# Gate/up Strassen–Winograd steps reworked to accumulate products in three PSUM banks, with product, operand and prefetch order rescheduled

A Trainium2 kernel in Tile, reviewed for correctness before it was run.

## The reference

~~~python
import math
import jax
import jax.numpy as jnp
from jax import lax
import numpy as np
D_MODEL = 1024
BATCH = 1
SEQ = 1024
DEPTH = 1
CHUNK = 64
Q_BLOCK = 128
ATT_HEADS = 8
HEAD_DIM = 64
ATT_WIDTH = ATT_HEADS * HEAD_DIM
LRU_WIDTH = D_MODEL - ATT_WIDTH
LRU_BLOCKS = 8
LRU_BLOCK_DIM = LRU_WIDTH // LRU_BLOCKS
CONV_WIDTH = 4
LRU_C = 8.0
D_FF = -(-8 * D_MODEL // (3 * 256)) * 256
IN_WIDTH = 3 * ATT_WIDTH + ATT_HEADS + 2 * LRU_WIDTH
NORM_EPS = 1e-6
kernel_name = "hymba_fox_rglru_swiglu_layer"
def rmsnorm(x, g):
    xf = x.astype(jnp.float32)
    y = xf * lax.rsqrt(jnp.mean(xf * xf, axis=-1, keepdims=True) + NORM_EPS)
    return (y * g.astype(jnp.float32)).astype(x.dtype)
def forgetting_attention(q, k, v, cum_logf):
    seq = q.shape[2]
    scale = 1.0 / math.sqrt(HEAD_DIM)
    outs = []
    for start in range(0, seq, Q_BLOCK):
        end = start + Q_BLOCK
        qb = q[:, :, start:end]
        kb = k[:, :, :end]
        vb = v[:, :, :end]
        s = jnp.einsum('bhqd,bhkd->bhqk', qb, kb).astype(jnp.float32) * scale
        s = s + (cum_logf[:, :, start:end, None] - cum_logf[:, :, None, :end])
        mask = jnp.arange(start, end)[:, None] >= jnp.arange(end)[None, :]
        s = jnp.where(mask[None, None], s, -jnp.inf)
        p = jax.nn.softmax(s, axis=-1).astype(vb.dtype)
        outs.append(jnp.einsum('bhqk,bhkd->bhqd', p, vb))
    return jnp.concatenate(outs, axis=2)
def causal_depthwise_conv(x, w, b):
    seq = x.shape[1]
    xp = jnp.pad(x, ((0, 0), (CONV_WIDTH - 1, 0), (0, 0)))
    y = b
    for j in range(CONV_WIDTH):
        y = y + xp[:, j:j + seq] * w[j]
    return y
def _lin_combine(c1, c2):
    a1, b1 = c1
    a2, b2 = c2
    return a1 * a2, a2 * b1 + b2
def rg_lru(x, w_a, b_a, w_x, b_x, lam):
    bsz, seq, ch = x.shape
    xb = x.reshape(bsz, seq, LRU_BLOCKS, LRU_BLOCK_DIM)
    gate_a = jnp.einsum('bsnd,nde->bsne', xb, w_a).reshape(bsz, seq, ch) + b_a
    gate_x = jnp.einsum('bsnd,nde->bsne', xb, w_x).reshape(bsz, seq, ch) + b_x
    r = jax.nn.sigmoid(gate_a.astype(jnp.float32))
    i = jax.nn.sigmoid(gate_x.astype(jnp.float32))
    log_a = -LRU_C * r * jax.nn.softplus(-lam.astype(jnp.float32))
    a = jnp.exp(log_a)
    u = jnp.sqrt(-jnp.expm1(2.0 * log_a)) * (i * x.astype(jnp.float32))
    _, h = lax.associative_scan(_lin_combine, (a, u), axis=1)
    return h.astype(x.dtype)
def setup_inputs(seed: int = 0) -> dict:
    key = jax.random.key(seed)
    ks = jax.random.split(key, 20)
    f32 = jnp.float32
    nrm = lambda k, shape, s: jax.random.normal(k, shape, f32) * s
    x = jax.random.normal(ks[0], (BATCH, SEQ, D_MODEL), f32)
    norm1_g = 1.0 + nrm(ks[1], (DEPTH, D_MODEL), 0.02)
    w_in = nrm(ks[2], (DEPTH, D_MODEL, IN_WIDTH), D_MODEL ** -0.5)
    q_norm_g = 1.0 + nrm(ks[3], (DEPTH, HEAD_DIM), 0.02)
    k_norm_g = 1.0 + nrm(ks[4], (DEPTH, HEAD_DIM), 0.02)
    b_f = 2.0 + nrm(ks[5], (DEPTH, ATT_HEADS), 0.5)
    conv_w = nrm(ks[6], (DEPTH, CONV_WIDTH, LRU_WIDTH), CONV_WIDTH ** -0.5)
    conv_b = nrm(ks[7], (DEPTH, LRU_WIDTH), 0.01)
    w_a = nrm(ks[8], (DEPTH, LRU_BLOCKS, LRU_BLOCK_DIM, LRU_BLOCK_DIM), LRU_BLOCK_DIM ** -0.5)
    b_a = nrm(ks[9], (DEPTH, LRU_WIDTH), 0.01)
    w_x = nrm(ks[10], (DEPTH, LRU_BLOCKS, LRU_BLOCK_DIM, LRU_BLOCK_DIM), LRU_BLOCK_DIM ** -0.5)
    b_x = nrm(ks[11], (DEPTH, LRU_WIDTH), 0.01)
    ac = jax.random.uniform(ks[12], (DEPTH, LRU_WIDTH), f32, 0.9, 0.999)
    a0 = ac ** (1.0 / LRU_C)
    lam = jnp.log(a0) - jnp.log1p(-a0)
    attn_out_g = 1.0 + nrm(ks[13], (DEPTH, ATT_WIDTH), 0.02)
    lru_out_g = 1.0 + nrm(ks[14], (DEPTH, LRU_WIDTH), 0.02)
    w_out = nrm(ks[15], (DEPTH, D_MODEL, D_MODEL), D_MODEL ** -0.5)
    norm2_g = 1.0 + nrm(ks[16], (DEPTH, D_MODEL), 0.02)
    w_gate = nrm(ks[17], (DEPTH, D_MODEL, D_FF), D_MODEL ** -0.5)
    w_up = nrm(ks[18], (DEPTH, D_MODEL, D_FF), D_MODEL ** -0.5)
    w_down = nrm(ks[19], (DEPTH, D_FF, D_MODEL), D_FF ** -0.5)
    return {"x": x, "norm1_g": norm1_g, "w_in": w_in, "q_norm_g": q_norm_g,
            "k_norm_g": k_norm_g, "b_f": b_f, "conv_w": conv_w, "conv_b": conv_b,
            "w_a": w_a, "b_a": b_a, "w_x": w_x, "b_x": b_x, "lam": lam,
            "attn_out_g": attn_out_g, "lru_out_g": lru_out_g, "w_out": w_out,
            "norm2_g": norm2_g, "w_gate": w_gate, "w_up": w_up, "w_down": w_down}
def reference(x, norm1_g, w_in, q_norm_g, k_norm_g, b_f, conv_w, conv_b, w_a, b_a,
              w_x, b_x, lam, attn_out_g, lru_out_g, w_out, norm2_g, w_gate, w_up,
              w_down):
    bsz, seq, _ = x.shape
    split_at = [ATT_WIDTH, 2 * ATT_WIDTH, 3 * ATT_WIDTH, 3 * ATT_WIDTH + ATT_HEADS,
                3 * ATT_WIDTH + ATT_HEADS + LRU_WIDTH]
    for l in range(DEPTH):
        h = rmsnorm(x, norm1_g[l])
        proj = h @ w_in[l]
        q, k, v, f_logit, lru_x, lru_gate = jnp.split(proj, split_at, axis=-1)
        q = rmsnorm(q.reshape(bsz, seq, ATT_HEADS, HEAD_DIM), q_norm_g[l])
        k = rmsnorm(k.reshape(bsz, seq, ATT_HEADS, HEAD_DIM), k_norm_g[l])
        v = v.reshape(bsz, seq, ATT_HEADS, HEAD_DIM)
        q, k, v = (t.transpose(0, 2, 1, 3) for t in (q, k, v))
        log_f = jax.nn.log_sigmoid(f_logit.astype(jnp.float32) + b_f[l].astype(jnp.float32))
        cum_logf = jnp.cumsum(log_f, axis=1).transpose(0, 2, 1)
        att = forgetting_attention(q, k, v, cum_logf)
        att = att.transpose(0, 2, 1, 3).reshape(bsz, seq, ATT_WIDTH)
        xc = causal_depthwise_conv(lru_x, conv_w[l], conv_b[l])
        hr = rg_lru(xc, w_a[l], b_a[l], w_x[l], b_x[l], lam[l])
        rec = hr * jax.nn.gelu(lru_gate)
        mixed = jnp.concatenate([rmsnorm(att, attn_out_g[l]), rmsnorm(rec, lru_out_g[l])], axis=-1)
        x = x + mixed @ w_out[l]
        h2 = rmsnorm(x, norm2_g[l])
        x = x + (jax.nn.silu(h2 @ w_gate[l]) * (h2 @ w_up[l])) @ w_down[l]
    return x
_drawn_inputs = setup_inputs
def setup_inputs(seed=0):
    import zlib
    import numpy as np
    out = dict(_drawn_inputs(seed))
    spreads = {}
    factors = {'q_norm_g': 5.483,
     'k_norm_g': 6.994,
     'b_a': 21.635,
     'b_x': 8.0,
     'attn_out_g': 58.458,
     'lru_out_g': 66.734,
     'norm2_g': 14.359}
    for name, (base, spread) in spreads.items():
        noise = np.random.default_rng([zlib.crc32(name.encode()), seed]).standard_normal(out[name].shape)
        drawn = base * np.exp(spread * noise) if base else spread * noise
        out[name] = jnp.asarray(drawn.astype(out[name].dtype))
    for name, factor in factors.items():
        out[name] = (out[name] * factor).astype(out[name].dtype)
    return out
~~~

## The kernel before

This version passed the check below.

Parts that the change does not touch are left out, as marked.

~~~python
import math
from contextlib import ExitStack
import concourse.bass as bass
import concourse.tile as tile
from concourse import mybir
from concourse.masks import make_identity
from concourse._compat import with_exitstack
F32 = mybir.dt.float32
F32R = mybir.dt.float32r
BF16 = mybir.dt.bfloat16
I32 = mybir.dt.int32
AF = mybir.ActivationFunctionType
ALU = mybir.AluOpType
AX = mybir.AxisListType
PSUM = bass.MemoryType.PSUM
DRAM = bass.MemoryType.DRAM
P = 128
S = 1024
D = 1024
H = 8
HD = 64
AW = 512
FF = 2816
NB = S // P
KC = D // P
NFT = FF // P
EPS = 1e-6
NEG = -1e30
@with_exitstack
def hymba_layer(ctx: ExitStack, tc: tile.TileContext, x, norm1_g, w_in, q_norm_g, k_norm_g, b_f,
# ... lines 31 to 36 left out
    cp = ctx.enter_context(tc.tile_pool(name="cp", bufs=1))
    sl = ctx.enter_context(tc.tile_pool(name="sl", bufs=1))
    dr = ctx.enter_context(tc.tile_pool(name="dr", bufs=1, space=DRAM))
    psp = ctx.enter_context(tc.tile_pool(name="psp", bufs=1, space=PSUM))
    def slot(tag, name, dt=F32, shape=(P, 1024)):
        return sl.tile(list(shape), dt, tag=tag, name=name)
    def big(tag, name, shape=(P, 4, 1024)):
        return sl.tile(list(shape), F32R, tag=tag, name=name)
    BANKS = {"st": 3, "o": 2, "mx": 2, "tr": 1}
    A4, B4 = ("st", "st", "st", "tr"), ("o", "o", "mx", "mx")
    def bank(tag, name):
        return psp.tile([P, 512], F32, tag=tag, name=name, bufs=BANKS[tag])
    cyc = [0]
    def any_bank(name, tags=("st", "st", "st", "o", "o", "mx")):
        cyc[0] += 1
        return bank(tags[cyc[0] % len(tags)], name)
    def split(src, h, l, gain=None):
        if gain is None:
            act.copy(out=h, in_=src)
# ... lines 56 to 81 left out
    ones1 = cp.tile([P, P], F32, name="ones1")
# ... lines 83 to 87 left out
    neghalf = cp.tile([P, 64], F32, name="neghalf")
    pool.memset(neghalf, -0.5)
    ident = cp.tile([P, P], F32, name="ident")
    make_identity(nc, ident)
    identb = cp.tile([P, P], BF16, name="identb")
    mq = cp.tile([P, P], BF16, name="mq")
    mk = cp.tile([P, 2 * P], BF16, name="mk")
    NV = 42
    vrow = slot("q3", "vrow", F32, (NV, P))
    vcol = cp.tile([P, NV], F32, name="vcol")
    bft = cp.tile([P, H], F32, name="bft")
    nlc = cp.tile([P, 4], F32, name="nlc")
    rsR = cp.tile([P, NB], F32, name="rsR")
    rsA = cp.tile([P, NB], F32, name="rsA")
    ss1 = cp.tile([P, NB], F32, name="ss1")
    rs1 = cp.tile([P, NB], F32, name="rs1")
    ss2 = cp.tile([P, NB], F32, name="ss2")
    rs2 = cp.tile([P, NB], F32, name="rs2")
    fz = cp.tile([P, H, NB], F32, name="fz")
# ... lines 107 to 109 left out
    fd = dr.tile([2, H, S], F32, name="fd")
    rd = dr.tile([H, S], F32, name="rd")
    x1d = dr.tile([S, D], F32, name="x1d")
    def small_constants():
# ... lines 114 to 130 left out
        e4 = cp.tile([P, 4], F32, name="e4")
        d4 = cp.tile([P, 4], F32, name="d4")
        p4 = cp.tile([P, 4], F32, name="p4")
# ... lines 134 to 142 left out
    s2t = cp.tile([P, 64], F32, name="s2t")
    nt = cp.tile([P, 2, 16], F32, name="nt")
# ... lines 145 to 181 left out
    VW = 65
    KA, QA, KB, QB = range(4)
    sets = [None, None]
    QM = [None, None]
# ... lines 186 to 213 left out
    def max_steps(h):
        s, qm, kb = sets[h % 2], QM[h % 2], kbs[h % 3]
        nm = cp.tile([P, 16], F32, tag="nm", name=f"nm{h}", bufs=2)
# ... lines 217 to 230 left out
        def rows(half):
            def step():
# ... lines 233 to 236 left out
                mr = cp.tile([4, P], F32R, tag="mr", name=f"mr{h}{half}", bufs=4)
# ... lines 238 to 249 left out
    with tc.tile_pool(name="pp", bufs=1) as pp:
        CH = {"g0": (2056, 256), "g1": (2312, 256), "x0": (1544, 256), "x1": (1800, 256), "k0": (512, 256), "k1": (768, 256),
              "q0": (0, 256), "q1": (256, 256), "v0": (1024, 256), "v1": (1280, 256)}
        ORDER = ["g0", "g1", "x0", "x1", "v0", "v1", "k0", "k1", "q0", "q1"]
        W = {}
        def load_w(c):
            c0, n = CH[c]
            q = []
            for kk in range(4):
# ... lines 259 to 262 left out
                else:
                    raw = pp.tile([P, 2, 264], F32, tag="wr", name=f"wr{c}_{kk}", bufs=3)
# ... lines 265 to 272 left out
                else:
                    h = pp.tile([P, 2, 264], F32R, tag="wh", name=f"wh{c}_{kk}", bufs=6)
                    l = pp.tile([P, 2, 264], F32R, tag="wl", name=f"wl{c}_{kk}", bufs=6)
# ... lines 276 to 320 left out
        G = [slot("s%d" % t, f"G{t}") for t in range(4)]
# ... lines 322 to 342 left out
        sqR = cp.tile([P, S], F32, tag="sqacc", name="sqR")
# ... lines 344 to 373 left out
        def lru(t):
            xc, xss, r, i = xcs[t]
            e = pp.tile([P, S], F32, tag="sq", name=f"e{t}")
# ... lines 377 to 397 left out
        n2lc = cp.tile([P, 4], F32, name="n2lc")
        dve.tensor_scalar(out=n2lc, in0=nlc, scalar1=-2.0, scalar2=None, op0=ALU.mult)
        lnhalf = cp.tile([P, 1], F32, name="lnhalf")
# ... lines 401 to 405 left out
        def evac_qk(c, dst, nm):
            def f(ps, b):
# ... lines 408 to 410 left out
                if b % 4 == 3:
                    o = dst[c][b // 4].rearrange("p b (h d) -> p (b h) d", d=HD)
                    if (nm, c, b) == ("q", 1, 7):
                        sq = cp.tile([P, 16, HD], F32, tag="sqacc", name="sqlast")
                    else:
                        sq = pp.tile([P, 16, HD], F32, tag="sq", name=f"sq{nm}{c}{b}")
                    act.activation(out=sq, in_=o, func=AF.Square)
                    rs = cp.tile([P, 16], F32, tag="rs", name=f"rs{nm}{c}{b}", bufs=2)
# ... lines 419 to 422 left out
        def alloc(dst, c, tag):
            for half in range(2):
                dst[c][half] = slot("%s%d" % (tag, 2 * c + half), f"{tag}n{c}{half}", F32, (P, 4, 256))
        def proj_vkq(c, dst, evac, n=256, mid=None, hooks=(), late=None):
            next_w(c)
            alloc(dst, int(c[1]), c[0])
# ... lines 429 to 442 left out
        def log_f():
            dve.tensor_add(out=fz, in0=fz, in1=bft.unsqueeze(2).broadcast_to([P, H, NB]))
            z = fz.rearrange("p h b -> p (h b)")
            ft_ = cp.tile([P, 64], F32, name="ft_")
            fe = cp.tile([P, 64], F32, name="fe")
            fp = cp.tile([P, 64], F32, name="fp")
# ... lines 449 to 522 left out
    az = az_stack.enter_context(tc.tile_pool(name="az", bufs=1))
    kb2 = az.tile([P, S], F32R, name="kb2")
# ... lines 525 to 527 left out
    for i in range(2):
        vh = az.tile([P, NB + 1, VW], F32R, name=f"vh{i}")
        vl = az.tile([P, NB + 1, VW], F32R, name=f"vl{i}")
# ... lines 531 to 534 left out
    sqA = cp.tile([P, S], F32, tag="sqacc", name="sqA")
    def vprep(h):
        c, cc = h // 4, (h % 4) * HD
        vh, vl = vsets[h % 2]
        for half in range(2):
            src = vn[c][half][:, :, cc:cc + HD]
            h_, l_ = vh[:, half * 4:half * 4 + 4, :HD], vl[:, half * 4:half * 4 + 4, :HD]
            act.copy(out=h_, in_=src)
            pool.tensor_sub(out=l_, in0=src, in1=f32(h_))
    attr = [None] * 4
    dqs = [None] * 4
    nring = [0]
    def att_steps(h):
# ... lines 548 to 553 left out
        def mk_step(half, j):
            jmax = 4 * half + 3
            def scores():
# ... lines 557 to 561 left out
                N = 512 - off
                ps = bank("st", f"st{h}_{half}_{j}")
                diag = j >= 4 * half
                pe.matmul(ps[:, off:], s[:, KA, j * P:(j + 1) * P], s[:, QA, qs:qs + N], start=True, stop=False)
                pe.matmul(ps[:, off:], kb[:67, j * P:(j + 1) * P], s[:67, QB, qs:qs + N], start=False, stop=not diag)
                if diag:
                    pe.matmul(ps[:, off:m0 + P], identb, mk[:, 2 * P - (m0 + P - off):], start=False, stop=True)
                pt = az.tile([P, 512], F32, tag="pt", name=f"pt{h}_{half}_{j}", bufs=3)
                i = nring[0] % 4
                nring[0] += 1
                ph, pl = ringh[:, i, :], ringl[:, i, :]
                act.activation(out=pt[:, off:], in_=ps[:, off:], func=AF.Exp)
                if nring[0] % 2:
                    act.copy(out=ph[:, off:], in_=pt[:, off:])
                else:
                    dve.tensor_copy(out=ph[:, off:], in_=pt[:, off:])
                dve.tensor_sub(out=pl[:, off:], in0=pt[:, off:], in1=f32(ph[:, off:]))
                state[half, j] = (off, ph, pl)
            def pv():
# ... lines 581 to 583 left out
                ot = state[half]
                for m, (a, r) in enumerate(((vhf, ph), (vlf, ph), (vhf, pl))):
                    pe.matmul(ot[:, off:], a[:, j * VW:j * VW + P], r[:, off:], start=(j == 0 and m == 0), stop=(j == jmax and m == 2))
                if j == jmax:
                    if o == 0 and half == 0:
                        attr[p] = az.tile([P, S], F32, tag="attr", name=f"attr{p}")
                        dqs[p] = cp.tile([P, 4, 4], F32, tag="dq", name=f"dq{p}", bufs=2)
                    oe = az.tile([VW, 512], F32, tag="oe", name=f"oe{h}{half}", bufs=2)
                    act.copy(out=oe, in_=ot[:VW, :])
                    if h == 7:
                        finish_half(half, oe)
# ... lines 595 to 599 left out
    def finish_pair(p):
# ... lines 601 to 603 left out
        attl[p] = slot("k%d" % p, f"attl{p}", F32R)
        pool.tensor_mul(out=a, in0=a, in1=rb)
        split(a, atth[p], attl[p], gain=col(Ag + p))
        if p == 0:
            act.activation(out=sqA, in_=a, func=AF.Square)
        else:
            act.activation(out=rb, in_=a, func=AF.Square)
            pool.tensor_add(out=sqA, in0=sqA, in1=rb)
    def spread(p, heads):
        o0, o1 = heads[0], heads[-1] + 1
# ... lines 614 to 616 left out
        rb = az.tile([P, S], F32, tag="rb", name=f"rb{p}")
# ... lines 618 to 620 left out
    def finish_6():
        rb = spread(3, (0,))
        pool.tensor_mul(out=attr[3][:HD, :], in0=attr[3][:HD, :], in1=rb[:HD, :])
    def finish_half(half, oe):
        if atth[3] is None:
            atth[3] = slot("q3", "atth3", F32R)
            attl[3] = slot("k3", "attl3", F32R)
        ps = bank("mx", f"den{half}")
        for j in range(4):
            pe.matmul(ps[:, j:j + 1], oe[HD:VW, j * P:(j + 1) * P], ones1[HD:VW, 0:1], start=True, stop=True)
        rc = dqs[3][:, 2 + half, :]
        dve.reciprocal(out=rc, in_=ps[:, :4])
        ps = bank("mx", f"rec{half}")
        for j in range(4):
            pe.matmul(ps[:HD, j * P:(j + 1) * P], rc[:, j:j + 1].broadcast_to([P, HD]), ident, start=True, stop=True)
        a = attr[3]
        dve.tensor_mul(out=a[HD:, hs(half)], in0=oe[:HD, :], in1=ps[:HD, :])
        rb = az.tile([P, S], F32, tag="rb", name=f"rbl{half}")
        split(a[:, hs(half)], atth[3][:, hs(half)], attl[3][:, hs(half)], gain=col(Ag + 3))
        act.activation(out=rb[:, 512:], in_=a[:, hs(half)], func=AF.Square)
        dve.tensor_add(out=sqA[:, hs(half)], in0=sqA[:, hs(half)], in1=rb[:, 512:])
    wr_tile = [None, None]
    def fill_load(c4):
        t = big("hF", f"worec{c4}", (P, 2, 4, 256))
        for k2 in (0, 2):
            raw = az.tile([P, 2, 256], F32, tag="wor", name=f"wor{c4}{k2}", bufs=2)
            sp.dma_start(out=raw, in_=w_out[0, (4 + k2) * P:(6 + k2) * P, c4 * 256:(c4 + 1) * 256].rearrange("(k p) c -> p k c", p=P))
            split(raw, t[:, 0, k2:k2 + 2, :], t[:, 1, k2:k2 + 2, :])
        wr_tile[0] = t
    def fill_unit(c4, b):
        cs = slice(c4 * 256, (c4 + 1) * 256)
        xp = az.tile([P, 256], F32, tag="xp", name=f"xp{c4}{b}", bufs=2)
# ... lines 653 to 655 left out
        for kc in range(4):
            ah, al = rech[kc][:, b * P:(b + 1) * P], recl[kc][:, b * P:(b + 1) * P]
            for a, r in ((ah, t[:, 0, kc, :]), (al, t[:, 0, kc, :]), (ah, t[:, 1, kc, :])):
                pe.matmul(ps[:, :256], a, r, start=(n == 0), stop=(n == 11))
                n += 1
        dve.scalar_tensor_tensor(out=xp, in0=ps[:, :256], scalar=rsR[:, b:b + 1], in1=xp, op0=ALU.mult, op1=ALU.add)
        sp.dma_start(out=x1d[b * P:(b + 1) * P, cs], in_=xp)
    fills = []
    for c4 in range(4):
        fills.append(lambda c4=c4: fill_load(c4))
        fills += [lambda c4=c4, b=b: fill_unit(c4, b) for b in range(NB)]
    FILL = (4, 8, 4, 6, 6, 1, 3, 9)
    LAG = (3, 3, 2, 3, 2, 3, 3, 2)
    RATE = (9, 12, 10, 10, 8, 9, 9, 12)
    VP = (1, 3, 10, 6, 5, 6, 6, 1)
    FIN = (3, 11, 10, 11, 8, 7, 3, 2)
    woa = []
    def load_wa(kc, half):
# ... lines 674 to 678 left out
        raw = az.tile([P, 512], F32, tag="wor", name=f"woa{kc}{half}", bufs=2)
        sp.dma_start(out=raw, in_=w_out[0, kc * P:(kc + 1) * P, hs(half)])
        split(raw, h[:, hs(half)], l[:, hs(half)])
    vprep(0)
    pend = []
    for h in range(H):
        extra = []
        if h % 2 == 0 and h + 2 < H:
            extra.append(lambda: prep(h // 2 + 1))
        if h + 2 < H:
            extra.append(lambda: load_max(h + 2))
        if h + 1 < H:
            extra += max_steps(h + 1)
            extra.insert(VP[h], lambda: vprep(h + 1))
        if h >= 2 and h % 2 == 0:
            extra.insert(FIN[h], lambda: finish_pair(h // 2 - 1))
        if h == 7:
            extra += [lambda kc=kc, half=half: load_wa(kc, half) for kc in range(4) for half in range(2)]
            extra.insert(3, finish_6)
        steps = att_steps(h)
        ne = nf = 0
        for i, (sc, pv) in enumerate(steps):
            sc()
            pend.append(pv)
            if len(pend) > LAG[h]:
                pend.pop(0)()
            while ne < len(extra) and (ne + 1) * RATE[h] <= (i + 1) * len(extra):
                extra[ne]()
                ne += 1
            while fills and nf * len(steps) < (i + 1) * FILL[h]:
                fills.pop(0)()
                nf += 1
        if h + 2 < H:
            load_rest(h + 2)
        if h == 6:
            while fills:
                fills.pop(0)()
            x1b = [sl.tile([P, 2, 1024], F32, tag=t, name="x1" + t) for t in ("hB", "hF")]
# ... lines 717 to 721 left out
    def mm_out(groups):
        for kc in range(4):
            wh, wl = woa[kc]
            for ps, b, half in groups:
                bh, bl = atth[kc][:, b * P:(b + 1) * P], attl[kc][:, b * P:(b + 1) * P]
                for m, (a, r) in enumerate(((bh, wh), (bl, wh), (bh, wl))):
                    pe.matmul(ps, a, r[:, hs(half)], start=(kc == 0 and m == 0), stop=(kc == 3 and m == 2))
    az_stack.close()
    NPR = NFT // 2
    gz = ctx.enter_context(tc.tile_pool(name="gz", bufs=1))
    def slots4(t, nm):
        q = [slot("%s%d" % (t, i), f"{nm}{i}", F32R, (P, 2, 512)) for i in range(4)]
        return q[:2], q[2:]
    def half_pair(ta, tb, nm):
        return tuple((t[:, :2], t[:, 2:]) for t in (big(ta, nm + ta, (P, 4, 512)), big(tb, nm + tb, (P, 4, 512))))
    def one_big(t, nm):
        t = big(t, nm, (P, 8, 512))
        return (t[:, 0:2], t[:, 2:4]), (t[:, 4:6], t[:, 6:8])
    def chunk(t, k):
        return t[k // 2][:, k % 2, :]
    B11 = one_big("hC", "B11")
    B21 = half_pair("hD", "hE", "B21")
    B12 = slots4("s", "B12")
    B22 = slots4("r", "B22")
    B = {(0, 0): B11, (0, 1): B12, (1, 0): B21, (1, 1): B22}
    raws = {}
    def load_raw(nm, n):
        src = w_gate if nm == "g" else w_up
        for j in range(2):
            raw = slot("v%d" % (2 * (nm == "u") + j), f"{nm}raw{n}{j}", F32, (P, 4, 256))
            sp.dma_start(out=raw, in_=src[0, j * 512:(j + 1) * 512, n * 256:(n + 1) * 256].rearrange("(k p) c -> p k c", p=P))
            raws[nm, j] = raw
    def blk(nm, i, j):
        return raws[nm, j][:, :, i * P:(i + 1) * P]
    def op_tiles(name):
        return (gz.tile([P, 4, P], F32R, tag="ah", name=name + "h", bufs=7),
                gz.tile([P, 4, P], F32R, tag="al", name=name + "l", bufs=7))
    def make_op(src, name):
        h, l = op_tiles(name)
        split(src, h, l)
        return h, l
    gd = dr.tile([NFT, P, S], F32, name="gd")
    gts = {}
    def g_tiles(n):
        gts[n] = [slot("x%d" % (2 * (n % 2) + i), f"g{n}{i}") for i in range(2)]
    def spill(n, i):
        f, g = 2 * n + i, gts[n][i]
        sp.dma_start(out=gd[f], in_=g)
        if f < ND:
            s3 = tz.tile([P, 512], F32, tag="s3", name=f"s3_{f}", bufs=2)
            dve.tensor_sub(out=s3, in0=g[:, :512], in1=g[:, 512:])
            sp.dma_start(out=sd[f], in_=s3)
    def product(ps, ops, bb, first, last):
        ah, al = ops
        m = 0
        for k in range(4):
            for a, b in ((ah, bb[0]), (ah, bb[1]), (al, bb[0])):
                pe.matmul(ps, a[:, k, :], chunk(b, k), start=first and m == 0, stop=last and m == 11)
                m += 1
    def classic(nm, i, half, ops):
        ps = any_bank(f"c{nm}{i}{half}", A4)
        for j in range(2):
            product(ps, ops[nm, i, j], B[j, half], j == 0, j == 1)
        g = gts[0][i][:, hs(half)]
        if nm == "g":
            act.activation(out=g, in_=ps, func=AF.Silu)
        else:
            dve.tensor_mul(out=g, in0=g, in1=ps)
    ops0 = {}
    def classic_ops(i):
        for nm in "gu":
            for j in range(2):
                ops0[nm, i, j] = make_op(blk(nm, i, j), f"c{nm}{i}{j}")
    with tc.tile_pool(name="nz", bufs=1) as nz:
        g2 = nz.tile([P, D], F32, name="g2")
        sp.dma_start(out=g2, in_=norm2_g[0:1, :].broadcast_to([P, D]))
        for b in range(4, NB):
            sp.dma_start(out=x1[b], in_=x1d[b * P:(b + 1) * P, :])
        x2d = dr.tile([S, D], F32, name="x2d")
        def norm2_block(b):
            xn = nz.tile([P, D], F32, tag="xn", name=f"x2n{b}", bufs=1)
            act.activation(out=xn, in_=x1[b], func=AF.Square, accum_out=ss2[:, b:b + 1])
            rstd(rs2[:, b:b + 1], ss2[:, b:b + 1], D, neghalf[:, 0:1])
            dve.scalar_tensor_tensor(out=xn, in0=x1[b], scalar=rs2[:, b:b + 1], in1=g2, op0=ALU.mult, op1=ALU.mult)
            ts = slice((b % 4) * P, (b % 4 + 1) * P)
            for kg in range(4):
                ps = any_bank(f"t2{b}{kg}", A4)
                for j in range(2):
                    kc = kg * 2 + j
                    pe.transpose(ps[:, j * P:(j + 1) * P], xn[:, kc * P:(kc + 1) * P], ident)
                h, l = (t[kg % 2][:, :, ts] for t in B[kg // 2, b // 4])
                split(ps[:, :256].rearrange("p (k t) -> p k t", k=2), h, l)
        for b0, nb in ((0, 2), (2, 1), (3, 1), (4, 1), (5, 1), (6, 1), (7, 1)):
            groups = [(any_bank(f"wa{b}{half}", B4), b, half) for b in range(b0, b0 + nb) for half in range(2)]
            mm_out(groups)
            if b0 in (0, 3):
                sumsq_to_rstd(sqA, rsA, AW, bank("tr", f"ssA{b0}"), *((0, 4) if b0 == 0 else (4, 8)))
            for ps, b, half in groups:
                dve.scalar_tensor_tensor(out=x1[b][:, hs(half)], in0=ps, scalar=rsA[:, b:b + 1], in1=x1[b][:, hs(half)], op0=ALU.mult, op1=ALU.add)
            for b in range(b0, b0 + nb):
                sp.dma_start(out=x2d[b * P:(b + 1) * P, :], in_=x1[b])
            for b in ((0, 1) if b0 == 2 else (b0 - 1,) if b0 else ()):
                norm2_block(b)
            if b0 == 5:
                load_raw("g", 0)
                load_raw("u", 0)
            if b0 == 6:
                classic_ops(0)
        g_tiles(0)
        seq = ("o1 g00 N7 ta0 g10 rw tb0 ta1 g11 tb1 ta2 g01 tb2 ta3 mk0 u00 tb3 mk1 u01 mk2 u10 sp0 mk3 mk4 u11 mk5 sp1 "
               "mk6").split()
        i7 = seq.index("N7")
        for q in seq[:i7]:
            classic_ops(1) if q == "o1" else classic(q[0], int(q[1]), int(q[2]), ops0)
        norm2_block(7)
    tz = ctx.enter_context(tc.tile_pool(name="tz", bufs=1))
    def temp(name):
        return tz.tile([P, 512], F32, tag="sf", name=name, bufs=4)
    ND = NFT // 2
    TD = {"T1": 0, "T3": 1, "T4": 2, "T2": 3}
    td = dr.tile([ND, P, 4, 512], F32, name="td")
    sd = dr.tile([ND, P, 512], F32, name="sd")
    wds = {}
    def load_wd(f):
        wds[f] = wd = tz.tile([P, 4, 512], F32, tag="wd", name=f"wd{f}", bufs=1)
        for i in range(2):
            rows = slice((ND * i + f) * P, (ND * i + f + 1) * P)
            sp.dma_start(out=wd[:, 2 * i:2 * i + 2, :], in_=w_down[0, rows, :].rearrange("p (j c) -> p j c", j=2))
    def sum_wd(f, m):
        wd = wds[f]
        o, a, b = ((0, 1, 0), (1, 3, 1), (3, 3, 0), (2, 2, 3))[m]
        dve.tensor_sub(out=wd[:, o, :], in0=wd[:, a, :], in1=wd[:, b, :])
        if m == 3:
            sp.dma_start(out=td[f], in_=wd)
    T1 = slots4("q", "T1")
    T2 = slots4("k", "T2")
    T3 = one_big("hA", "T3")
    T4 = half_pair("hB", "hF", "T4")
    def ck(t, k):
        return chunk(t[0], k), chunk(t[1], k)
    tsum = {}
    def t_sums(k):
        if k % 2 == 0:
            t = tz.tile([P, 4, 512], F32, tag="wd", name=f"ts{k}", bufs=1)
            u = [t[:, i, :] for i in range(4)]
        else:
            u = [temp(f"ts{k}{i}") for i in range(4)]
        for i, blk_ in enumerate((B11, B12, B21, B22)):
            h, l = ck(blk_, k)
            dve.tensor_add(out=u[i], in0=f32(h), in1=f32(l))
        for o, x_, y_ in ((0, 1, 0), (1, 3, 1), (3, 3, 0), (2, 2, 3)):
            dve.tensor_sub(out=u[o], in0=u[x_], in1=u[y_])
        tsum[k] = u
    def t_split(k):
        for i, t in ((3, T2), (0, T1), (1, T3), (2, T4)):
            split(tsum[k][i], *ck(t, k))
    class Step:
        def __init__(self, nm, n):
            self.nm, self.n, self.ops, self.S = nm, n, {}, None
        def sums(self):
            def s4(x):
                return x.rearrange("p (k c) -> p k c", k=4)
            nm, n = self.nm, self.n
            s1, s2, s3, s4_ = (s4(temp(f"S{i}{nm}{n}")) for i in range(1, 5))
            pool.tensor_add(out=s1, in0=blk(nm, 1, 0), in1=blk(nm, 1, 1))
            pool.tensor_sub(out=s2, in0=s1, in1=blk(nm, 0, 0))
            pool.tensor_sub(out=s4_, in0=blk(nm, 0, 1), in1=s2)
            pool.tensor_sub(out=s3, in0=blk(nm, 0, 0), in1=blk(nm, 1, 0))
            self.S = s1, s2, s3, s4_
        def make(self, i):
            nm = self.nm
            if i == 0:
                self.sums()
            src = (lambda: blk(nm, 0, 0), lambda: blk(nm, 0, 1), lambda: self.S[1], lambda: self.S[0],
                   lambda: self.S[3], lambda: self.S[2], lambda: blk(nm, 1, 1))[i]()
            self.ops[i] = make_op(src, f"a{nm}{self.n}{i}")
        def run(self, after):
            nm, n = self.nm, self.n
            up = nm == "u"
            banks = B4 if up else A4
            tp, tu = (slot("s%d" % (2 * up + i), f"pu{nm}{n}{i}") for i in range(2))
            p1, p5, u1, u2 = tp[:, :512], tp[:, 512:], tu[:, :512], tu[:, 512:]
            if not up:
                g_tiles(n)
            G = {(i, j): gts[n][i][:, hs(j)] for i in range(2) for j in range(2)}
            def result(i, j, x, y, tmp):
                g = G[i, j]
                if up:
                    dve.tensor_add(out=tmp, in0=x, in1=y)
                    dve.tensor_mul(out=g, in0=g, in1=tmp)
                else:
                    dve.tensor_add(out=g, in0=x, in1=y)
                    act.activation(out=g, in_=g, func=AF.Silu)
            for i in range(7):
                ps = any_bank(f"P{nm}{n}{i}", banks)
                product(ps, self.ops[i], (B11, B21, T2, T1, B22, T3, T4)[i], True, True)
                if i == 0:
                    act.copy(out=p1, in_=ps)
                elif i == 1:
                    result(0, 0, p1, ps, u2)
                elif i == 2:
                    dve.tensor_add(out=u1, in0=p1, in1=ps)
                elif i == 3:
                    act.copy(out=p5, in_=ps)
                    pool.tensor_add(out=p1, in0=u1, in1=p5)
                elif i == 4:
                    result(0, 1, p1, ps, p1)
                    if up:
                        spill(n, 0)
                elif i == 5:
                    dve.tensor_add(out=u2, in0=u1, in1=ps)
                    result(1, 1, u2, p5, p5)
                else:
                    result(1, 0, u2, ps, u2)
                    if up:
                        spill(n, 1)
                after(i)
    for q in seq[i7 + 1:]:
        if q == "o1":
            classic_ops(1)
        elif q[0] in "gu":
            classic(q[0], int(q[1]), int(q[2]), ops0)
        elif q == "rw":
            load_raw("g", 1)
            load_raw("u", 1)
            steps = [Step(nm, n) for n in range(1, NPR) for nm in "gu"]
        elif q[:2] == "mk":
            steps[0].make(int(q[2]))
        else:
            {"ta": t_sums, "tb": t_split, "sp": lambda i: spill(0, i)}[q[:2]](int(q[2]))
    UNITS = {"hA": 8, "hC": 8, "hB": 4, "hD": 4, "hE": 4, "hF": 4}
    raw = {}
    held = {}
    def places(*tags):
        r = []
        for t in tags:
            n = UNITS.get(t, 2)
            u = slot(t, "d" + t, F32, (P, n, 512))
            r += [(u, i) for i in range(n)]
        return r
    def at(pl, b):
        u, m = pl[b]
        return u[:, m, :]
    def load_d(nm, k0, pl):
        held[nm, k0] = pl
        i, j = int(nm[1]) - 1, int(nm[-1]) - 1
        while pl:
            u, m0 = pl[0]
            m = 1
            while m < min(4, len(pl)) and pl[m][0] is u and pl[m][1] == m0 + m:
                m += 1
            if nm in TD:
                src = td[k0:k0 + m, :, TD[nm], :].rearrange("f p c -> p f c")
            elif nm == "S3":
                src = sd[k0:k0 + m].rearrange("f p t -> p f t")
            elif nm[0] == "A":
                f0 = ND * j + k0
                src = gd[f0:f0 + m, :, hs(i)].rearrange("f p t -> p f t")
            else:
                f0 = ND * i + k0
                src = w_down[0, f0 * P:(f0 + m) * P, hs(j)].rearrange("(f p) c -> p f c", p=P)
# ... lines 983 to 987 left out
    PRODUCTS = (("P1", "A11", "B11"), ("P2", "A12", "B21"), ("P7", "S3", "T3"), ("P5", "S1", "T1"), ("P6", "S2", "T2"),
                ("P3", "S4", "B22"), ("P4", "A22", "T4"))
    dsteps = [(nm, a_, b_, k) for nm, a_, b_ in PRODUCTS for k in range(ND)]
    SUMS = {"S1": ("add", "A21", "A22", "A21"), "S2": ("sub", "A21", "A11", "A21"), "S4": ("sub", "A12", "A21", "A12")}
    sum_d, src_d, ops_d = {}, {}, {}
    def sum_of(nm, k):
        if nm not in SUMS:
            return raw[nm, k]
        if (nm, k) not in sum_d:
            op, x_, y_, to = SUMS[nm]
            u = raw[to, k]
            (dve.tensor_add if op == "add" else dve.tensor_sub)(out=u, in0=raw[x_, k], in1=raw[y_, k])
            sum_d[nm, k] = u
        return sum_d[nm, k]
# ... lines 1002 to 1005 left out
    def operand(n, i):
        if n < len(dsteps):
            h, l = (t.rearrange("p k c -> p (k c)") for t in op_tiles(f"d{n}{i}"))
            split(src_d[n][i], h, l)
            ops_d[n, i] = h, l
    x2t = {}
# ... lines 1012 to 1015 left out
    def write(i, j, b, src):
        sp.dma_start(out=out[0, (4 * i + b) * P:(4 * i + b + 1) * P, hs(j)], in_=src)
    last = {}
    def end_step(i):
        if i == 0:
            load_d("A11", 0, places("v2", "v3"))
            load_d("B11", 0, places("v0", "v1"))
            load_d("A11", 4, places("x3"))
            load_d("B11", 4, places("x2"))
            for n in range(3):
                source(n)
        elif i == 1:
            load_d("A11", 6, places("hE"))
            load_d("B11", 6, places("hD"))
        elif i == 2:
            last["k0"] = places("k0")
            load_d("A11", 10, last["k0"][:1])
            load_d("B11", 10, last["k0"][1:])
            load_d("B21", 0, places("hC"))
        elif i == 3:
            load_d("A12", 0, places("k1", "k2", "k3", "q0"))
        elif i == 4:
            load_d("A12", 8, places("q1"))
            load_d("B21", 8, places("q2"))
        elif i == 5:
            load_d("S3", 0, places("r0", "r1", "r2", "r3"))
        if i < 6:
            operand(i // 2, i % 2)
    for k, st in enumerate(steps):
        def after(i):
            f, m = divmod(7 * k + i - 4, 12)
            if 0 <= f < ND:
                if m == 0:
                    load_wd(f)
                elif 7 <= m < 11:
                    sum_wd(f, m - 7)
            if k + 1 < len(steps):
                steps[k + 1].make(i)
            else:
                end_step(i)
        if st.n + 1 < NPR:
            load_raw(st.nm, st.n + 1)
        st.run(after)
    sq2 = cp.tile([P, 2, 512], F32, tag="sqacc", name="sq2")
    hf = places("hF")
    hb = places("hB")
    q3 = places("q3")
    four = hf[1:] + [(sq2, 0)]
    load_d("A12", 10, q3[:1])
    load_d("B21", 10, q3[1:])
    load_x2(0, 0, four)
    load_d("S3", 8, places("x1"))
    load_d("S3", 10, hf[:1])
    load_d("A21", 0, places("hA"))
    load_d("A22", 0, places("s0", "s1", "s2", "s3"))
    load_d("A21", 8, places("x0"))
    load_d("A21", 10, hb[3:])
    load_d("A22", 8, hb[:3])
    NEXT = {("P1", 3): (("T3", 0, "B11", 0),), ("P1", 5): (("T3", 4, "B11", 4),), ("P1", 8): (("T3", 6, "B11", 6),),
            ("P1", 10): (("T3", 10, "B11", 10),),
            ("P2", 7): (("T1", 0, "B21", 0),), ("P2", 9): (("T1", 8, "B21", 8),), ("P2", 10): (("T1", 10, "B21", 10),),
            ("P7", 7): (("T2", 0, "S3", 0),), ("P7", 9): (("T2", 8, "S3", 8),), ("P7", 10): (("T2", 10, "S3", 10),),
            ("P5", 0): (("B22", 0, "T3", 0), ("B22", 4, "T3", 4), ("B22", 6, "T3", 6), ("B22", 10, None, 0)),
            ("P6", 0): (("T4", 0, "T1", 0), ("T4", 8, "T1", 8), ("T4", 10, "T1", 10))}
    set0, set1 = A4, B4
    BANK = {"P1": set0, "P3": set0}
    AHEAD = 2
    acc = {}
    val = {}
    def add(x_, b, y_):
        dve.tensor_add(out=at(x_, b), in0=at(x_, b), in1=at(y_, b))
    for n, (nm, a_, b_, pos) in enumerate(dsteps):
        begin, end = pos == 0, pos == ND - 1
        if begin:
            acc[nm] = [bank(t, f"{nm}{b}") for b, t in enumerate(BANK.get(nm, set1))]
        source(n + AHEAD + 1)
        if n + AHEAD > 2:
            for i in range(2):
                operand(n + AHEAD, i)
        for to, k0, of, m0 in NEXT.get((nm, pos), ()):
            load_d(to, k0, held[of, m0] if of else [(sq2, 1)])
        if nm == "P7":
            if pos == 4:
                val["q"] = four
                for b in range(4):
                    act.copy(out=at(four, b), in_=acc["P1"][b])
        if nm == "P5" and 2 <= pos < 6:
            sum_of("S2", pos - 2)
        if nm == "P6" and 7 <= pos < 11:
            b = pos - 7
            if b == 0:
                val["a"] = places("hE")
            dve.tensor_add(out=at(val["a"], b), in0=at(val["b"], b), in1=acc["P1"][b])
            add(val["b"], b, val["q"])
        if nm == "P3":
            if pos < 4:
                add(val["a"], pos, val["p6"])
            if pos == 4:
                load_x2(1, 1, places("k1", "k2"))
            if pos == 8:
                pl = places("hA")
                load_x2(0, 1, pl[:4])
                load_x2(1, 0, pl[4:])
            if pos in (9, 10):
                for b in (2 * pos - 18, 2 * pos - 17):
                    add(val["a"], b, x2t[0, 1])
        if nm == "P4" and pos < 4:
            add(val["q"], pos, val["p6"])
            add(val["q"], pos, x2t[1, 0])
        if nm == "P4" and 4 <= pos < 8:
            b = pos - 4
            add(val["b"], b, val["p6"])
            add(val["b"], b, x2t[1, 1])
            write(1, 1, b, at(val["b"], b))
        if end and nm == "P5":
            val["b"] = places("v2", "v3")
        if end and nm == "P6":
            val["p6"] = places("x3", "k0")
        (ah, al), (bh, bl) = ops_d.pop((n, 0)), ops_d.pop((n, 1))
        for b in range(4):
            bs = slice(b * P, (b + 1) * P)
            ps = acc[nm][b]
            for m, (x_, y_) in enumerate(((ah, bh), (al, bh), (ah, bl))):
                pe.matmul(ps, x_[:, bs], y_, start=(begin and m == 0), stop=(end and m == 2))
            if not end:
                continue
            if nm in ("P5", "P6"):
                act.copy(out=at(val["b" if nm == "P5" else "p6"], b), in_=ps)
                continue
            u = at({"P1": x2t[0, 0], "P2": x2t[0, 0], "P3": val.get("a"), "P7": val.get("q"), "P4": val.get("q")}[nm], b)
# ... lines 1146 to 1148 left out
_INS = ["x", "norm1_g", "w_in", "q_norm_g", "k_norm_g", "b_f", "conv_w", "conv_b", "w_a", "b_a", "w_x", "b_x", "lam",
        "attn_out_g", "lru_out_g", "w_out", "norm2_g", "w_gate", "w_up", "w_down"]
_OUTS = [((1, 1024, 1024), "float32")]
def kernel(**inputs):
# ... lines 1153 to 1156 left out
    from concourse.bass_utils import run_bass_kernel_spmd as _run
    nc = _bacc.Bacc("TRN2", target_bir_lowering=False, num_devices=1, dynamic_dma_scratch_size=2048)
    arrays, args = {}, []
    for name in _INS:
        a = _np.ascontiguousarray(inputs[name])
        arrays[f"in_{name}_dram"] = a
        args.append(nc.dram_tensor(f"in_{name}_dram", a.shape, _mybir.dt.from_np(a.dtype), kind="ExternalInput").ap())
    for i, (shape, dtype) in enumerate(_OUTS):
        dt = _mybir.dt.from_np(_np.dtype(dtype))
        args.append(nc.dram_tensor(f"out_{i}_dram", shape, dt, kind="ExternalOutput").ap())
# ... lines 1167 to 1171 left out
~~~

## The change

Each gate or up step forms four output blocks from seven block products. The new version chains the products that share a sum inside one PSUM bank (`x_`, `z_`, `w_`), reading partial sums out between products, so fewer vector and pool additions are needed. Operand sums, operand splitting, the T-matrix split and the final-step loads are reordered to follow the new product order. The `w_down` sums are spread with a period of 13 slots, starting from one load issued before the first step.

~~~diff
--- before.py
+++ after.py
@@ -770,14 +770,14 @@
         if f < ND:
             s3 = tz.tile([P, 512], F32, tag="s3", name=f"s3_{f}", bufs=2)
             dve.tensor_sub(out=s3, in0=g[:, :512], in1=g[:, 512:])
             sp.dma_start(out=sd[f], in_=s3)
-    def product(ps, ops, bb, first, last):
+    def product(ps, ops, bb, first, last, more=False):
         ah, al = ops
         m = 0
         for k in range(4):
             for a, b in ((ah, bb[0]), (ah, bb[1]), (al, bb[0])):
-                pe.matmul(ps, a[:, k, :], chunk(b, k), start=first and m == 0, stop=last and m == 11)
+                pe.matmul(ps, a[:, k, :], chunk(b, k), start=first and m == 0, stop=last and m == 11, skip_group_check=more)
                 m += 1
     def classic(nm, i, half, ops):
         ps = any_bank(f"c{nm}{i}{half}", A4)
         for j in range(2):
@@ -828,9 +828,9 @@
             if b0 == 6:
                 classic_ops(0)
         g_tiles(0)
         seq = ("o1 g00 N7 ta0 g10 rw tb0 ta1 g11 tb1 ta2 g01 tb2 ta3 mk0 u00 tb3 mk1 u01 mk2 u10 sp0 mk3 mk4 u11 mk5 sp1 "
-               "mk6").split()
+               "mk6 wd0").split()
         i7 = seq.index("N7")
         for q in seq[:i7]:
             classic_ops(1) if q == "o1" else classic(q[0], int(q[1]), int(q[2]), ops0)
         norm2_block(7)
@@ -872,9 +872,9 @@
         for o, x_, y_ in ((0, 1, 0), (1, 3, 1), (3, 3, 0), (2, 2, 3)):
             dve.tensor_sub(out=u[o], in0=u[x_], in1=u[y_])
         tsum[k] = u
     def t_split(k):
-        for i, t in ((3, T2), (0, T1), (1, T3), (2, T4)):
+        for i, t in ((0, T1), (3, T2), (1, T3), (2, T4)):
             split(tsum[k][i], *ck(t, k))
     class Step:
         def __init__(self, nm, n):
             self.nm, self.n, self.ops, self.S = nm, n, {}, None
@@ -884,56 +884,53 @@
             nm, n = self.nm, self.n
             s1, s2, s3, s4_ = (s4(temp(f"S{i}{nm}{n}")) for i in range(1, 5))
             pool.tensor_add(out=s1, in0=blk(nm, 1, 0), in1=blk(nm, 1, 1))
             pool.tensor_sub(out=s2, in0=s1, in1=blk(nm, 0, 0))
+            pool.tensor_sub(out=s3, in0=blk(nm, 0, 0), in1=blk(nm, 1, 0))
             pool.tensor_sub(out=s4_, in0=blk(nm, 0, 1), in1=s2)
-            pool.tensor_sub(out=s3, in0=blk(nm, 0, 0), in1=blk(nm, 1, 0))
             self.S = s1, s2, s3, s4_
         def make(self, i):
             nm = self.nm
             if i == 0:
                 self.sums()
-            src = (lambda: blk(nm, 0, 0), lambda: blk(nm, 0, 1), lambda: self.S[1], lambda: self.S[0],
-                   lambda: self.S[3], lambda: self.S[2], lambda: blk(nm, 1, 1))[i]()
+            src = (lambda: blk(nm, 0, 0), lambda: self.S[0], lambda: self.S[1], lambda: blk(nm, 0, 1),
+                   lambda: self.S[2], lambda: self.S[3], lambda: blk(nm, 1, 1))[i]()
             self.ops[i] = make_op(src, f"a{nm}{self.n}{i}")
         def run(self, after):
             nm, n = self.nm, self.n
             up = nm == "u"
-            banks = B4 if up else A4
+            x_, z_, w_ = (any_bank(f"P{nm}{n}{i}", B4 if up else A4) for i in range(3))
             tp, tu = (slot("s%d" % (2 * up + i), f"pu{nm}{n}{i}") for i in range(2))
-            p1, p5, u1, u2 = tp[:, :512], tp[:, 512:], tu[:, :512], tu[:, 512:]
+            p1, p5, u1 = tp[:, :512], tp[:, 512:], tu[:, :512]
             if not up:
                 g_tiles(n)
             G = {(i, j): gts[n][i][:, hs(j)] for i in range(2) for j in range(2)}
-            def result(i, j, x, y, tmp):
+            def result(i, j, x, y=None):
                 g = G[i, j]
                 if up:
-                    dve.tensor_add(out=tmp, in0=x, in1=y)
-                    dve.tensor_mul(out=g, in0=g, in1=tmp)
+                    if y is not None:
+                        dve.tensor_add(out=y, in0=x, in1=y)
+                        x = y
+                    dve.tensor_mul(out=g, in0=g, in1=x)
                 else:
-                    dve.tensor_add(out=g, in0=x, in1=y)
-                    act.activation(out=g, in_=g, func=AF.Silu)
-            for i in range(7):
-                ps = any_bank(f"P{nm}{n}{i}", banks)
-                product(ps, self.ops[i], (B11, B21, T2, T1, B22, T3, T4)[i], True, True)
-                if i == 0:
-                    act.copy(out=p1, in_=ps)
-                elif i == 1:
-                    result(0, 0, p1, ps, u2)
-                elif i == 2:
-                    dve.tensor_add(out=u1, in0=p1, in1=ps)
+                    if y is not None:
+                        dve.tensor_add(out=g, in0=x, in1=y)
+                        x = g
+                    act.activation(out=g, in_=x, func=AF.Silu)
+            for i, (ps, bb) in enumerate(((x_, B11), (z_, T1), (x_, T2), (w_, B21), (x_, T3), (z_, B22), (x_, T4))):
+                product(ps, self.ops[i], bb, i in (0, 1, 3), True, i in (2, 4, 5, 6))
+                if i < 3:
+                    act.copy(out=(p1, p5, u1)[i], in_=ps)
                 elif i == 3:
-                    act.copy(out=p5, in_=ps)
-                    pool.tensor_add(out=p1, in0=u1, in1=p5)
+                    result(0, 0, ps, p1)
                 elif i == 4:
-                    result(0, 1, p1, ps, p1)
+                    result(1, 1, ps, p5)
+                elif i == 5:
+                    result(0, 1, ps, u1)
                     if up:
                         spill(n, 0)
-                elif i == 5:
-                    dve.tensor_add(out=u2, in0=u1, in1=ps)
-                    result(1, 1, u2, p5, p5)
                 else:
-                    result(1, 0, u2, ps, u2)
+                    result(1, 0, ps)
                     if up:
                         spill(n, 1)
                 after(i)
     for q in seq[i7 + 1:]:
@@ -947,9 +944,9 @@
             steps = [Step(nm, n) for n in range(1, NPR) for nm in "gu"]
         elif q[:2] == "mk":
             steps[0].make(int(q[2]))
         else:
-            {"ta": t_sums, "tb": t_split, "sp": lambda i: spill(0, i)}[q[:2]](int(q[2]))
+            {"ta": t_sums, "tb": t_split, "sp": lambda i: spill(0, i), "wd": load_wd}[q[:2]](int(q[2]))
     UNITS = {"hA": 8, "hC": 8, "hB": 4, "hD": 4, "hE": 4, "hF": 4}
     raw = {}
     held = {}
     def places(*tags):
@@ -1034,17 +1031,17 @@
             load_d("B21", 0, places("hC"))
         elif i == 3:
             load_d("A12", 0, places("k1", "k2", "k3", "q0"))
         elif i == 4:
-            load_d("A12", 8, places("q1"))
             load_d("B21", 8, places("q2"))
         elif i == 5:
+            load_d("A12", 8, places("q1"))
             load_d("S3", 0, places("r0", "r1", "r2", "r3"))
         if i < 6:
             operand(i // 2, i % 2)
     for k, st in enumerate(steps):
         def after(i):
-            f, m = divmod(7 * k + i - 4, 12)
+            f, m = divmod(7 * k + i + 1, 13)
             if 0 <= f < ND:
                 if m == 0:
                     load_wd(f)
                 elif 7 <= m < 11:
~~~

## The check

The check is the build for the chip, then a run in the instruction-level simulator with its race detector on. The run must end, and the outputs must be finite and agree with the reference within bounds. The ways it can end:

A. it passes
B. a data race: two accesses to the same memory (SBUF, PSUM or DRAM) that nothing orders, a PSUM bank conflict among them
C. a semaphore race: a wait that different increments can meet, or an increment or clear that is not ordered with a wait and can change what the wait sees
D. deadlock or hang: instructions wait on each other for ever, whether the build finds the cycle, the simulator stops, or the run times out
E. NaN or inf turns up in an output or on the way
F. wrong values: finite, but they differ from the reference by more than the check allows
G. a read of memory that was never written or still holds another tile's data, or an access out of bounds
H. the build refuses the kernel: no space, an operand or instruction that the hardware rules do not allow, or a check of the builder such as low-precision accumulation
I. the chip stops the program with an error

## The review, before the run

**Algebra.** `sums` gives S1=A21+A22, S2=S1−A11, S3=A11−A21, S4=A12−S2. `t_sums` gives T1=B12−B11, T3=B22−B12, T2=B22−T1, T4=B21−T2.
- The new `make` order is A11, S1, S2, A12, S3, S4, A22. It pairs with B11, T1, T2, B21, T3, B22, T4.
- `x_` holds A11·B11, then +S2T2, +S3T3, +A22T4. `z_` holds S1T1, then +S4B22. `w_` holds A12·B21.
- C11=w+p1, C22=x+p5 after product 4, C12=z+u1 and C21=x after product 6. All four match the old formulas.
- `p1`, `p5` and `u1` are each consumed once, so the up path may overwrite them through `out=y`.

**PSUM flags.** `first` is true for i in (0,1,3), the first product in each bank. Products 2, 4, 5 and 6 start with `start=False` on a bank whose bits are set. Nothing else writes that bank meanwhile, and a start elsewhere clears only its own bank. The Trainium skill's "PSUM — Partial Sum Buffer" page says stop has no effect on the bits and a synchronised mid-group read is allowed. `skip_group_check=more` covers exactly the products that reopen a closed group.

**PSUM ordering.** The ACT copies of `x_` after products 0 and 2, and the DVE read after 4, are reads of the same tile that the next product in `x_` writes. Tile orders both directions.

**Banks.** A step takes three consecutive entries of a four-entry tag list. A4 gives at most three `st` and one `tr`; B4 gives at most two `o` and two `mx`. These fit `BANKS`. The previous step of the same set never depends on the next one.

**Vector operands.** Every DVE instruction has at most one PSUM input; any other is SBUF.

**Spills.** `gts[n][0]` is complete after results (0,0) at i=3 and (0,1) at i=5, where `spill(n, 0)` now sits. `gts[n][1]` is complete at i=6. `load_d("A12", 8, places("q1"))` reads gd[19] and gd[20]. gd[20] is written by `spill(10, 0)` at i=5, and the load has moved to `end_step(5)`, after it. `A12,0` reads gd[11..18], all from n≤9. `A12,10` reads gd[21], after the loop.

**w_down sums.** There are 20 steps × 7 = 140 calls, index 0..139. `divmod(7*k+i+1, 13)` loads f≥1 at 13f−1 and sums at 13f+6..13f+9. For f=10 the last sum is at index 139, the final call. f=0 is loaded by `wd0`. The single `wd` slot is free after `tb2`, and each later load follows the previous `td[f]` store.

**Tags reused in the last step.** T2 (`k`) is last used at 2 and refilled from 2. T1 (`q`) is used at 1 and refilled from 3. B22 (`r`) is used at 5 and refilled at 5. T3 (`hA`) and T4 (`hB`, `hF`) are refilled after the loop.

**Least trusted place.** `end_step(1)` still does `load_d("A11", 6, places("hE"))` and `load_d("B11", 6, places("hD"))`, but B21 lives in `hD`/`hE` and is now read by product 3.
- A tile's release depends on all of its accessors, so these DMAs wait for product 3.
- Product 3 needs `ops[3]`, made in the previous step, B21 and a B4 bank. It needs nothing from those DMAs or from later SP work, so no cycle forms. `operand` in `end_step` only needs k≤2, from `v0`–`v3`.
- The passing version already relied on this: `ta3 mk0 u00 tb3` writes four new `sf` tiles before `tb3` reads the old four, and `o1` makes an eighth operand against `bufs=7` before `g00`.
- The cost is a later prefetch, not a hazard.

**Operand slots.** Product i frees operand i before `make(i)` of the next step needs it. The `sf` temps are written s1, s2, s3, s4 and all split before the next `sums`.

**Uninitialised reads.** The second half of `tu` is no longer written, and nothing reads it.

**Numerics.** The same terms are summed in fp32, now in PSUM. The high/low operand splits are unchanged, so the error should be comparable.

Chances: A 87%, B 2%, C 1%, D 3%, E 1%, F 2%, G 1%, H 3%, I 0%.

Forecast: A

## The result

The version passed the check.

## An earlier try

An earlier version of this change produced NaN or inf:

~~~text
NonfiniteError: gd_5423 has 65536 nan elements, 50%
~~~

From that version to this one:

~~~diff
--- before.py
+++ after.py
@@ -765,24 +765,24 @@
     def g_tiles(n):
         gts[n] = [slot("x%d" % (2 * (n % 2) + i), f"g{n}{i}") for i in range(2)]
     def spill(n, i):
         f, g = 2 * n + i, gts[n][i]
         sp.dma_start(out=gd[f], in_=g)
         if f < ND:
             s3 = tz.tile([P, 512], F32, tag="s3", name=f"s3_{f}", bufs=2)
             dve.tensor_sub(out=s3, in0=g[:, :512], in1=g[:, 512:])
             sp.dma_start(out=sd[f], in_=s3)
-    def product(ps, ops, bb, first, last):
+    def product(ps, ops, bb, first, last, more=False):
         ah, al = ops
         m = 0
         for k in range(4):
             for a, b in ((ah, bb[0]), (ah, bb[1]), (al, bb[0])):
-                pe.matmul(ps, a[:, k, :], chunk(b, k), start=first and m == 0, stop=last and m == 11, skip_group_check=True)
+                pe.matmul(ps, a[:, k, :], chunk(b, k), start=first and m == 0, stop=last and m == 11, skip_group_check=more)
                 m += 1
     def classic(nm, i, half, ops):
         ps = any_bank(f"c{nm}{i}{half}", A4)
         for j in range(2):
             product(ps, ops[nm, i, j], B[j, half], j == 0, j == 1)
         g = gts[0][i][:, hs(half)]
         if nm == "g":
             act.activation(out=g, in_=ps, func=AF.Silu)
         else:
@@ -892,54 +892,50 @@
             nm = self.nm
             if i == 0:
                 self.sums()
             src = (lambda: blk(nm, 0, 0), lambda: self.S[0], lambda: self.S[1], lambda: blk(nm, 0, 1),
                    lambda: self.S[2], lambda: self.S[3], lambda: blk(nm, 1, 1))[i]()
             self.ops[i] = make_op(src, f"a{nm}{self.n}{i}")
         def run(self, after):
             nm, n = self.nm, self.n
             up = nm == "u"
-            x_, y_, z_ = (any_bank(f"P{nm}{n}{i}", B4 if up else A4) for i in range(3))
-            t = slot("s%d" % (2 * up), f"pu{nm}{n}")
-            p5, u1 = t[:, :512], t[:, 512:]
+            x_, z_, w_ = (any_bank(f"P{nm}{n}{i}", B4 if up else A4) for i in range(3))
+            tp, tu = (slot("s%d" % (2 * up + i), f"pu{nm}{n}{i}") for i in range(2))
+            p1, p5, u1 = tp[:, :512], tp[:, 512:], tu[:, :512]
             if not up:
                 g_tiles(n)
             G = {(i, j): gts[n][i][:, hs(j)] for i in range(2) for j in range(2)}
             def result(i, j, x, y=None):
                 g = G[i, j]
                 if up:
                     if y is not None:
                         dve.tensor_add(out=y, in0=x, in1=y)
                         x = y
                     dve.tensor_mul(out=g, in0=g, in1=x)
                 else:
                     if y is not None:
                         dve.tensor_add(out=g, in0=x, in1=y)
                         x = g
                     act.activation(out=g, in_=x, func=AF.Silu)
-            for i, (ps, bb) in enumerate(((x_, B11), (z_, T1), (y_, T2), (x_, B21), (y_, T3), (z_, B22), (y_, T4))):
-                product(ps, self.ops[i], bb, i < 2, True)
-                if i == 0:
-                    act.copy(out=y_, in_=x_)
-                elif i == 1:
-                    act.copy(out=p5, in_=z_)
-                elif i == 2:
-                    act.copy(out=u1, in_=y_)
+            for i, (ps, bb) in enumerate(((x_, B11), (z_, T1), (x_, T2), (w_, B21), (x_, T3), (z_, B22), (x_, T4))):
+                product(ps, self.ops[i], bb, i in (0, 1, 3), True, i in (2, 4, 5, 6))
+                if i < 3:
+                    act.copy(out=(p1, p5, u1)[i], in_=ps)
                 elif i == 3:
-                    result(0, 0, x_)
+                    result(0, 0, ps, p1)
                 elif i == 4:
-                    result(1, 1, y_, p5)
+                    result(1, 1, ps, p5)
                 elif i == 5:
-                    result(0, 1, z_, u1)
+                    result(0, 1, ps, u1)
                     if up:
                         spill(n, 0)
                 else:
-                    result(1, 0, y_)
+                    result(1, 0, ps)
                     if up:
                         spill(n, 1)
                 after(i)
     for q in seq[i7 + 1:]:
         if q == "o1":
             classic_ops(1)
         elif q[0] in "gu":
             classic(q[0], int(q[1]), int(q[2]), ops0)
         elif q == "rw":
@@ -1030,21 +1026,21 @@
             load_d("B11", 6, places("hD"))
         elif i == 2:
             last["k0"] = places("k0")
             load_d("A11", 10, last["k0"][:1])
             load_d("B11", 10, last["k0"][1:])
             load_d("B21", 0, places("hC"))
         elif i == 3:
             load_d("A12", 0, places("k1", "k2", "k3", "q0"))
         elif i == 4:
-            load_d("A12", 8, places("q1"))
             load_d("B21", 8, places("q2"))
         elif i == 5:
+            load_d("A12", 8, places("q1"))
             load_d("S3", 0, places("r0", "r1", "r2", "r3"))
         if i < 6:
             operand(i // 2, i % 2)
     for k, st in enumerate(steps):
         def after(i):
             f, m = divmod(7 * k + i + 1, 13)
             if 0 <= f < ND:
                 if m == 0:
                     load_wd(f)
~~~

## Which parts matter

Each of these was run through the same check:

- the change without its part at lines 876 to 889 (from `for i, t in ((3, T2), (0, T1), (1, T3), (2, T4)):`) of the kernel before: passed the check

## Why

The build accepted this version, and the simulator ran it with the race detector on and found the outputs within bounds. The riskiest places hold for these reasons.

**DRAM written before it is read.** In the last step, `n` is 10 and `nm` is "u". `spill(n, 0)` writes `gd[20]` there, and it is now called at `i == 5`, because `result(0, 1, ps, u1)` comes then. `load_d("A12", 8, places("q1"))` has `f0 = ND * j + k0` = 11 + 8 = 19 and two places, so it reads `gd[19:21]`. In this version the load sits under `elif i == 5:` of `end_step`, and `after(i)` follows the spill in `run`. The read is therefore traced after the write and depends on it.

**The earlier try.** It had the spill at `i == 5` but left that load under `elif i == 4:`. The load was then traced before any write of `gd[20]`, so the only dependency was that the later write must wait for the read. The load takes 2 × 128 × 512 = 131072 elements. The never-written half is 65536, which is exactly "65536 nan elements, 50%" on a tensor named `gd`. In the version before the change, the spill was at `i == 4`, just ahead of the load.

That try also differed in PSUM: `act.copy(out=y_, in_=x_)` seeded a bank that product 2 then accumulated into with `start=False`. No run separates the two differences. A spill of a half-NaN `g` would fit the count too, but the NaN would first have stood in the bank or in `g`, and the message names `gd`. The load is the better-supported cause. Whether the seed alone would have given right numbers is not run.

**Accumulation across products.** `product(ps, self.ops[i], bb, i in (0, 1, 3), True, i in (2, 4, 5, 6))` starts each of the three banks once. Each bank is a full [P, 512] fp32 tile, and every matmul writes all 512 columns. A later product without a start therefore adds to what the first one left. `x_` becomes P1, then adds S2·T2, S3·T3 and A22·T4. A start on product 2, 4 or 6 would have dropped the earlier sum; one on product 5 would have dropped P5 from C12. Neither is run.

**Reads between products.** `act.copy(out=(p1, p5, u1)[i], in_=ps)` and, among the `result` calls, `result(1, 1, ps, p5)` read the same tile that a later matmul writes. Tile orders those pairs in both directions.

**B21 against the early prefetch.** `load_d("A11", 6, places("hE"))` and `load_d("B11", 6, places("hD"))` are traced at `i == 1`, before product 3 reads B21 from those slots. The new tiles wait for the release of B21, which waits for all its readers. Product 3 needs nothing from those loads, so no cycle forms. The earlier try had the same order and reached the simulator.

**The `wd` slot.** Loads for f ≥ 1 fall at indices 13f − 1 and sums at 13f + 6 to 13f + 9. The last sum, for f = 10, lands on index 139, the last of 140 calls. Sums placed one index later would have lost that sum and the store of `td[10]` (not run).

**What the order of sums does.** Undoing the part at lines 876 to 889, the `t_split` order and the placing of `s3`, also passed. Those reorderings do not carry correctness. The runs do not settle whether the change is faster.

## On a chip

The PSUM page of the Trainium skill says a synchronised read of a partial sum in the middle of a group is allowed on hardware and that `last_mm` has no observable effect, which supports the reopened groups. It also says that two engines on one bank and quadrant at once raise a collision error, so a chip run still depends on the generated semaphores separating the ACT and DVE reads from the next product. Nothing shown is a chip run of this kernel.

## The review in hindsight

The forecast was right. The deciding step was the spill check: "gd[20] is written by `spill(10, 0)` at i=5, and the load has moved to `end_step(5)`, after it." It worked out the row indices of the load and compared them with the step in which the last row is stored. That is exactly the order that best explains the NaN of the earlier try.

The PSUM paragraph was also sound. It named the three products that start a bank, checked that each later product goes to a bank already written, and covered the reads of `x_` in between. The `hD`/`hE` prefetch, named as least trusted, did prove safe for the reason given: product 3 needs nothing from the waiting loads.

One part stayed thinner than the rest. The numerics were called "comparable" without any estimate of the effect of longer fp32 accumulation in PSUM; the run showed only that the outputs stay within the bounds.

## What to carry to other kernels

When a store moves later in a schedule, recompute for every load of that buffer which rows it reads and in which trip the last of them is written. A framework that orders accesses by code order will faithfully run a load that is traced before its store, and it reads whatever was there. When products are chained in one PSUM bank, list which matmul starts the bank and confirm that every later one covers columns and quadrants that a matmul has written since that start, with no other start in that bank and quadrant between. Put a nonzero seed through the tensor engine with a matmul that starts the bank, or add it after the bank is read out, because the skill's PSUM page says vector and scalar writes leave the written bits alone.
